# Expert phase: residual add of each token tile moved from the tile's end into the start of the next tile, with the PE's PSUM reuse wait moved to match

A Trainium2 kernel in raw Bass, reviewed for correctness before it was run.

## The reference

~~~python
import jax, jax.numpy as jnp
from jax import lax
import numpy as np
D_MODEL = 1024
BATCH = 1
SEQ = 1024
DEPTH = 1
DEC_BATCH = 1
DEC_SEQ = 256
PAST_LEN = 128
GRID_W = 64
BLOCK = 128
WINDOW = 128
ROPE_THETA = 10000.0
EPS = 1e-6
NEG_INF = -1e30
A_HEADS = 16
A_KV = 4
A_HD = 64
A_Q = A_HEADS * A_HD
A_KVW = A_KV * A_HD
B_HEADS = 8
B_KV = 2
B_HD = 128
B_Q = B_HEADS * B_HD
B_KVW = B_KV * B_HD
IN_COLS = A_Q + 2 * A_KVW + B_Q + 2 * B_KVW
IN_SPLITS = (A_Q, A_Q + A_KVW, A_Q + 2 * A_KVW, A_Q + 2 * A_KVW + B_Q, A_Q + 2 * A_KVW + B_Q + B_KVW)
N_BRANCH = 2
PK_HEADS = 8
N_KEYS = 128
N_EXPERTS = N_KEYS * N_KEYS
PK_DIM = 256
PK_HALF = PK_DIM // 2
PK_TOPK = 16
PEER_CHUNK = 128
kernel_name = 'hybrid_window_axial_peer_encoder'
def rmsnorm(x, g):
    xf = x.astype(jnp.float32)
    y = xf * lax.rsqrt(jnp.mean(xf * xf, axis=-1, keepdims=True) + EPS) * g.astype(jnp.float32)
    return y.astype(x.dtype)
def rope_cos_sin(pos, dim):
    inv = ROPE_THETA ** (-jnp.arange(0, dim, 2, dtype=jnp.float32) / dim)
    ang = pos.astype(jnp.float32)[:, None] * inv[None, :]
    ang = jnp.concatenate([ang, ang], axis=-1)
    return jnp.cos(ang), jnp.sin(ang)
def apply_rope(x, cos, sin):
    half = x.shape[-1] // 2
    rot = jnp.concatenate([-x[..., half:], x[..., :half]], axis=-1)
    return x * cos[None, :, None, :] + rot * sin[None, :, None, :]
def window_attention(q, k, v, sink):
    B, S = q.shape[0], q.shape[1]
    nb = S // BLOCK
    G = A_HEADS // A_KV
    qb = q.reshape(B, nb, BLOCK, A_KV, G, A_HD).transpose(1, 0, 2, 3, 4, 5)
    pad = ((0, 0), (BLOCK, BLOCK), (0, 0), (0, 0))
    kp = jnp.pad(k, pad)
    vp = jnp.pad(v, pad)
    scale = A_HD ** -0.5
    sink_b = sink.astype(jnp.float32).reshape(A_KV, G)[None, :, :, None, None]
    def one_block(args):
        i, qi = args
        start = i * BLOCK
        kb = lax.dynamic_slice_in_dim(kp, start, 3 * BLOCK, axis=1)
        vb = lax.dynamic_slice_in_dim(vp, start, 3 * BLOCK, axis=1)
        s = jnp.einsum('bqkgd,bjkd->bkgqj', qi, kb).astype(jnp.float32) * scale
        qpos = start + jnp.arange(BLOCK)
        kpos = start - BLOCK + jnp.arange(3 * BLOCK)
        mask = (jnp.abs(qpos[:, None] - kpos[None, :]) <= WINDOW) & (kpos[None, :] >= 0) & (kpos[None, :] < S)
        s = jnp.where(mask[None, None, None], s, NEG_INF)
        sk = jnp.broadcast_to(sink_b, s.shape[:-1] + (1,))
        p = jax.nn.softmax(jnp.concatenate([s, sk], axis=-1), axis=-1)[..., :-1]
        return jnp.einsum('bkgqj,bjkd->bqkgd', p.astype(vb.dtype), vb)
    o = lax.map(one_block, (jnp.arange(nb), qb))
    return o.transpose(1, 0, 2, 3, 4, 5).reshape(B, S, A_Q)
def dense_attention(q, k, v):
    B, S = q.shape[0], q.shape[1]
    nb = S // BLOCK
    G = B_HEADS // B_KV
    qb = q.reshape(B, nb, BLOCK, B_KV, G, B_HD).transpose(1, 0, 2, 3, 4, 5)
    scale = B_HD ** -0.5
    def one_block(qi):
        s = jnp.einsum('bqkgd,bjkd->bkgqj', qi, k).astype(jnp.float32) * scale
        p = jax.nn.softmax(s, axis=-1)
        return jnp.einsum('bkgqj,bjkd->bqkgd', p.astype(v.dtype), v)
    o = lax.map(one_block, qb)
    return o.transpose(1, 0, 2, 3, 4, 5).reshape(B, S, B_Q)
def parallel_mixer(h, w_in, w_gate, b_gate, sink, q_norm_g, k_norm_g, w_oa, w_ob, w_out):
    B, S, _ = h.shape
    proj = jnp.einsum('bsd,dc->bsc', h, w_in)
    qa, ka, va, qb, kb, vb = jnp.split(proj, IN_SPLITS, axis=-1)
    qa = qa.reshape(B, S, A_HEADS, A_HD)
    ka = ka.reshape(B, S, A_KV, A_HD)
    va = va.reshape(B, S, A_KV, A_HD)
    cos_a, sin_a = rope_cos_sin(jnp.arange(S), A_HD)
    oa = window_attention(apply_rope(qa, cos_a, sin_a), apply_rope(ka, cos_a, sin_a), va, sink)
    qb = rmsnorm(qb.reshape(B, S, B_HEADS, B_HD), q_norm_g)
    kb = rmsnorm(kb.reshape(B, S, B_KV, B_HD), k_norm_g)
    vb = vb.reshape(B, S, B_KV, B_HD)
    rows = S // GRID_W
    row = jnp.repeat(jnp.arange(rows), GRID_W)
    col = jnp.tile(jnp.arange(GRID_W), rows)
    half = B_HD // 2
    cr, sr = rope_cos_sin(row, half)
    cc, sc = rope_cos_sin(col, half)
    qb = jnp.concatenate([apply_rope(qb[..., :half], cr, sr), apply_rope(qb[..., half:], cc, sc)], axis=-1)
    kb = jnp.concatenate([apply_rope(kb[..., :half], cr, sr), apply_rope(kb[..., half:], cc, sc)], axis=-1)
    ob = dense_attention(qb, kb, vb)
    gates = jax.nn.sigmoid((jnp.einsum('bsd,dc->bsc', h, w_gate) + b_gate).astype(jnp.float32))
    ga, gb = jnp.split(gates, N_BRANCH, axis=-1)
    ya = jnp.einsum('bsc,cd->bsd', oa, w_oa).astype(jnp.float32)
    yb = jnp.einsum('bsc,cd->bsd', ob, w_ob).astype(jnp.float32)
    merged = (ga * ya + gb * yb).astype(h.dtype)
    return jnp.einsum('bsd,de->bse', merged, w_out)
def peer(h, w_query, sub_keys, expert_u, expert_v):
    B, S, D = h.shape
    T = B * S
    hc = h.reshape(T // PEER_CHUNK, PEER_CHUNK, D)
    def one_chunk(xc):
        qry = jnp.einsum('cd,dq->cq', xc, w_query).reshape(PEER_CHUNK, PK_HEADS, 2, PK_HALF)
        sc = jnp.einsum('chpd,hpnd->chpn', qry, sub_keys).astype(jnp.float32)
        s_top, i_top = lax.top_k(sc, PK_TOPK)
        cand = (s_top[:, :, 0, :, None] + s_top[:, :, 1, None, :]).reshape(PEER_CHUNK, PK_HEADS, PK_TOPK * PK_TOPK)
        cand_idx = (i_top[:, :, 0, :, None] * N_KEYS + i_top[:, :, 1, None, :]).reshape(PEER_CHUNK, PK_HEADS, PK_TOPK * PK_TOPK)
        best_s, pos = lax.top_k(cand, PK_TOPK)
        idx = jnp.take_along_axis(cand_idx, pos, axis=-1)
        g = jax.nn.softmax(best_s, axis=-1)
        u = expert_u[idx]
        v = expert_v[idx]
        act = jax.nn.gelu(jnp.einsum('chkd,cd->chk', u, xc).astype(jnp.float32), approximate=False)
        return jnp.einsum('chk,chkd->cd', (g * act).astype(v.dtype), v)
    out = lax.map(one_chunk, hc)
    return out.reshape(B, S, D)
def trunk(x, g_mix, w_in, w_gate, b_gate, sink, q_norm_g, k_norm_g, w_oa, w_ob, w_out,
          g_ffn, w_query, sub_keys, expert_u, expert_v, g_final):
    for l in range(DEPTH):
        h = rmsnorm(x, g_mix[l])
        x = x + parallel_mixer(h, w_in[l], w_gate[l], b_gate[l], sink[l], q_norm_g[l], k_norm_g[l],
                               w_oa[l], w_ob[l], w_out[l])
        h = rmsnorm(x, g_ffn[l])
        x = x + peer(h, w_query[l], sub_keys[l], expert_u[l], expert_v[l])
    return rmsnorm(x, g_final)
def setup_inputs(seed: int = 0) -> dict:
    key = jax.random.key(seed)
    ks = jax.random.split(key, 20)
    f32 = jnp.float32
    D = D_MODEL
    def nrm(k, shape, scale):
        return jax.random.normal(k, shape, f32) * scale
    return {
        'x_prompt': nrm(ks[0], (BATCH, SEQ, D), 1.0),
        'x_sample': nrm(ks[1], (DEC_BATCH, DEC_SEQ, D), 1.0),
        'g_mix': 1.0 + nrm(ks[2], (DEPTH, D), 0.02),
        'w_in': nrm(ks[3], (DEPTH, D, IN_COLS), D ** -0.5),
        'w_gate': nrm(ks[4], (DEPTH, D, N_BRANCH * D), D ** -0.5),
        'b_gate': nrm(ks[5], (DEPTH, N_BRANCH * D), 0.02),
        'sink': nrm(ks[6], (DEPTH, A_HEADS), 0.5),
        'q_norm_g': 1.0 + nrm(ks[7], (DEPTH, B_HD), 0.02),
        'k_norm_g': 1.0 + nrm(ks[8], (DEPTH, B_HD), 0.02),
        'w_oa': nrm(ks[9], (DEPTH, A_Q, D), A_Q ** -0.5),
        'w_ob': nrm(ks[10], (DEPTH, B_Q, D), B_Q ** -0.5),
        'w_out': nrm(ks[11], (DEPTH, D, D), D ** -0.5),
        'g_ffn': 1.0 + nrm(ks[12], (DEPTH, D), 0.02),
        'w_query': nrm(ks[13], (DEPTH, D, PK_HEADS * PK_DIM), D ** -0.5),
        'sub_keys': nrm(ks[14], (DEPTH, PK_HEADS, 2, N_KEYS, PK_HALF), PK_HALF ** -0.5),
        'expert_u': nrm(ks[15], (DEPTH, N_EXPERTS, D), D ** -0.5),
        'expert_v': nrm(ks[16], (DEPTH, N_EXPERTS, D), PK_HEADS ** -0.5),
        'g_final': 1.0 + nrm(ks[17], (D,), 0.02),
    }
def reference(x_prompt, x_sample, g_mix, w_in, w_gate, b_gate, sink, q_norm_g, k_norm_g, w_oa, w_ob, w_out,
              g_ffn, w_query, sub_keys, expert_u, expert_v, g_final):
    y_prompt = trunk(x_prompt, g_mix, w_in, w_gate, b_gate, sink, q_norm_g, k_norm_g, w_oa, w_ob, w_out,
                     g_ffn, w_query, sub_keys, expert_u, expert_v, g_final)
    y_sample = trunk(x_sample, g_mix, w_in, w_gate, b_gate, sink, q_norm_g, k_norm_g, w_oa, w_ob, w_out,
                     g_ffn, w_query, sub_keys, expert_u, expert_v, g_final)
    return (y_prompt, y_sample)
_drawn_inputs = setup_inputs
def setup_inputs(seed=0):
    import zlib
    import numpy as np
    out = dict(_drawn_inputs(seed))
    spreads = {}
    factors = {'g_mix': 4.646,
     'b_gate': 8.0,
     'sink': 8.0,
     'q_norm_g': 8.0,
     'k_norm_g': 8.0,
     'g_final': 8.251,
     'g_ffn': 8.0}
    for name, (base, spread) in spreads.items():
        noise = np.random.default_rng([zlib.crc32(name.encode()), seed]).standard_normal(out[name].shape)
        drawn = base * np.exp(spread * noise) if base else spread * noise
        out[name] = __import__('jax').numpy.asarray(drawn.astype(out[name].dtype))
    for name, factor in factors.items():
        out[name] = (out[name] * factor).astype(out[name].dtype)
    return out
~~~

## The kernel before

This version passed the check below.

Parts that the change does not touch are left out, as marked.

~~~python
import concourse.bass as bass
from concourse import mybir
from contextlib import ExitStack
F32 = mybir.dt.float32
F32R = mybir.dt.float32r
I32 = mybir.dt.int32
U32 = mybir.dt.uint32
ALU = mybir.AluOpType
ACT = mybir.ActivationFunctionType
AXX = mybir.AxisListType.X
P = 128
D = 1024
KD = D // P
SAMPLE, PROMPT = 256, 1024
TOK = SAMPLE + PROMPT
NT = TOK // P
ST = SAMPLE // P
PT_ = PROMPT // P
AH, AKV, AD = 16, 4, 64
BH, BKV, BD = 8, 2, 128
A_SCALE = AD ** -0.5
B_SCALE = BD ** -0.5
QA, KA, VA, QB, KB, VB, GATE = 0, 1024, 1280, 1536, 2560, 2816, 3072
COLS = GATE + 2 * D
CW = 512
EPS = 1e-6
NEG = -1e30
ROPE_W = 2 * AD + 2 * BD
HEADS, KEYS, TOPK = 8, 128, 16
SLOTS = HEADS * TOPK
Q = 32
# ... lines 32 to 51 left out
class Mem:
    def __init__(self, nc, ctx, sems, tag):
        self.nc, self.ctx, self.sems, self.tag = nc, ctx, sems, tag
    def sb(self, name, shape, dt=F32):
        return self.ctx.enter_context(self.nc.sbuf_tensor(f"{self.tag}_{name}", shape, dt))
    def ps(self, name, shape, dt=F32):
        return self.ctx.enter_context(self.nc.psum_tensor(f"{self.tag}_{name}", shape, dt))
    def sem(self, name):
        handle = self.nc.alloc_semaphore(name=f"{self.tag}_{name}")
# ... lines 61 to 67 left out
class Background:
    RING = 4
# ... lines 70 to 95 left out
    def store(self, sp, tile, out):
        sp.wait_ge(self.y_ready, tile + 1)
        sp.dma_start(out[tile * P:(tile + 1) * P, :], self.place[:, 3, :]).then_inc(self.stored, 16)
        sp.wait_ge(self.stored, 16 * (tile + 1))
    def gather(self, pool, tile, at, count, column):
        for k in range(count):
            if k % 2 == 0:
                pool.wait_ge(self.used, at.i * (at.per // 2) + ((at.base + k) // 2 + 1))
                pool.sem_inc(self.passed, 1)
            self.nc.gpsimd.indirect_dma_start(
                out=self.ring[:, k % self.RING, :], out_offset=None, in_=self.experts,
                in_offset=bass.IndirectOffsetOnAxis(ap=column(k), axis=0)).then_inc(self.row_ld[k % self.RING], 16)
    def gather_window(self, pool, tile, b, at, windows, count=8):
        cols = bass.ds(at(0) - tile * SLOTS, count)
        self.nc.gpsimd.tensor_copy(self.window[:, b, 0:count], self.idx[:, cols]).then_inc(self.window_set, 1)
        pool.wait_ge(self.window_set, windows(1))
        self.gather(pool, tile, at, count, lambda k: self.window[:, b, k:k + 1])
# ... lines 113 to 145 left out
    def finish(self, dve, link, tile):
# ... lines 147 to 153 left out
        nc.vector.scalar_tensor_tensor(place[:, 3, :], place[:, 2, :], stat[:, 2:3], place[:, 1, :],
                                       ALU.mult, ALU.mult).then_inc(self.y_ready, 1)
    def gelu(self, act, at, k):
        act.wait_ge(self.dotted, at(k + 2))
# ... lines 158 to 167 left out
def phase_project(nc, sems, tag, nt, x, g_mix, w_all, ident_d, proj, bg=None, x2=None, out=None):
    with ExitStack() as ctx:
# ... lines 170 to 173 left out
        WB = 2 if nt == 2 else 1
# ... lines 175 to 197 left out
        CHUNKS = COLS // CW
        BODY, TAIL = 24, 16
# ... lines 200 to 275 left out
        with nc.Block() as block:
            @block.sync
            def _(sp):
                if bg:
                    bg.load(sp, 0)
                def chunk(c, b, more):
                    if more:
                        sp.wait_ge(w_lo_ready, c(1))
# ... lines 284 to 301 left out
            def _(act):
                act.sem_inc(staged[0], 2)
                def split(b, c):
                    act.wait_ge(w_ld[b % WB], c(1) * 16 if WB == 1 else c.i * 16 + (c.base // 2 + 1) * 16)
                    nc.scalar.copy(w_hi[:, b, :, :], w[:, b % WB, :, :]).then_inc(w_hi_ready, 1)
                def chunk(c, b, more, slots):
                    for t in range(nt):
                        u = b * nt + t
# ... lines 310 to 325 left out
                for b in range(2):
                    chunk(At(0, 2, CHUNKS - 2 + b), b, not b, At(0, TAIL, (CHUNKS // 2 - 1) * BODY + b * TAIL) if bg else None)
                if bg:
                    bg.square_root(act, 0)
            @block.vector
            def _(dve):
# ... lines 332 to 335 left out
                def split(b, c):
                    dve.wait_ge(w_hi_ready, c(1))
                    nc.vector.tensor_tensor(w_lo[:, b, :, :], w[:, b % WB, :, :], w_hi[:, b, :, :].bitcast(F32),
                                            ALU.subtract).then_inc(w_lo_ready, 1)
                def chunk(c, b, more, slots):
                    for t in range(nt):
                        u = b * nt + t
# ... lines 343 to 346 left out
                        for i in hooks(t, slots.per if slots else 0):
                            bg.dots(dve, slots, 2 * i)
                            bg.add(dve, link, 0, slots, 2 * i)
                        if WB == 1 and t == 1 and more:
                            split(1 - b, At(c.i, 2, c.base + 1))
                    if WB == 2 and c.base < CHUNKS - 2:
                        split(b, At(c.i, 2, c.base + 2))
                for c in range(WB):
# ... lines 355 to 362 left out
                for b in range(2):
                    chunk(At(0, 2, CHUNKS - 2 + b), b, not b, At(0, TAIL, (CHUNKS // 2 - 1) * BODY + b * TAIL) if bg else None)
                if bg:
                    bg.finish(dve, link, 0)
# ... lines 367 to 372 left out
            def _(pe):
                with pe.Fori(0, CHUNKS // 2) as j:
                    for b in range(2):
                        pe.wait_ge(w_lo_ready, j * 2 + (b + 1))
                        for t in range(nt):
                            u = b * nt + t
                            pe.wait_ge(staged[u % 2], j * nt + (u // 2 + 1))
                            for k in range(KD):
                                cols = slice(t * P, (t + 1) * P)
                                for n, (h, v) in enumerate(((hT_hi, w_hi), (hT_hi, w_lo), (hT_lo, w_hi))):
                                    last = nc.tensor.matmul(acc[:, u % 4, :], h[:, k, cols], v[:, b, k, :],
                                                            start=(k == 0 and n == 0), stop=(k == KD - 1 and n == 2))
                            last.then_inc(mm_tile, 1)
def rope_steps(e, link, out, x, tmp, cos, sin, heads, sections):
# ... lines 387 to 400 left out
def phase_attend(nc, sems, tag, nt, proj, rope, masks, sink, q_norm_g, k_norm_g, ident_d, mixed, bg=None):
    with ExitStack() as ctx:
        m = Mem(nc, ctx, sems, tag)
        BQK = 1280
        NB = BQK // BD
# ... lines 406 to 416 left out
        with ExitStack() as kctx:
# ... lines 418 to 425 left out
            KRA = AKV * 2 * P
# ... lines 427 to 526 left out
        NH = AH + BH
        nk = nt
        FILLS = 4 + AH + BH * -(-nk // 4) + 4
        SW = 3 * P + 1
# ... lines 531 to 540 left out
        O = m.sb("O", [P, 2 * D])
        OT = m.sb("OT", [P, 2 * D])
        S = m.ps("S", [P, 4 * 512])
# ... lines 544 to 558 left out
        AHEAD = 3
        DOTS = [8, 10, 12, 14, 18, 18, 19, 19]
        GELUS = [15, 20]
        ADDS = [16, 16, 17, 17, 21, 21, 22, 22]
        def steps():
            done = 0
            for k in range(NH + 1):
                upto = min(k + AHEAD, AH - 1) if k + 1 < AH else k + 1
                while k < NH and done <= min(upto, NH - 1):
                    yield "scores", done
                    done += 1
# ... lines 570 to 578 left out
        LAST = {7: 0, 15: 1, 19: 2, 23: 3}
        FIRST = {0: 0, 8: 1, 16: 2, 20: 3}
# ... lines 581 to 596 left out
        def pairs(e, body, first=False, last=False):
# ... lines 598 to 601 left out
            if hi > lo:
                with e.Fori(0, hi - lo) as j:
                    body(j, lo)
            if last and n > lo:
                body(0, n - 1)
        def rope_a(e, link, n, b, tmp):
# ... lines 608 to 615 left out
        with nc.Block() as block:
            @block.sync
            def _(sp):
# ... lines 619 to 627 left out
                def pair(j, p):
                    last_pair = p == nt // 2 - 1
                    for b in range(2):
# ... lines 631 to 634 left out
                        sp.dma_start(mixed[bass.ds(n(0) * P, P), :], OT[:]).then_inc(ot_stored, 16)
                        if not last_pair:
                            load(b, n(2) * P)
                pairs(sp, pair, last=True)
                sp.wait_ge(ot_stored, 16 * (nt + 1))
            @block.gpsimd
            def _(pool):
# ... lines 642 to 645 left out
                def pair(j, p):
                    link.enter(j, 10 if p else 6)
                    for b in range(2):
                        n = At(j, 2, 2 * p + b)
                        pool.wait_ge(q_ld[b], j * 48 + 48 * (p + 1))
                        if p == 0 and b == 0:
                            rope_a(nc.gpsimd, link, n, b, qtmp[:]).then_inc(q_ready, 1)
                            pool.wait_ge(q_ready, 1)
# ... lines 654 to 666 left out
            def _(act):
                act.sem_inc(t_free[0], 1)
                def pair(j, p):
                    for b in range(2):
# ... lines 671 to 679 left out
                        for stage, k in steps():
# ... lines 681 to 689 left out
                            elif stage == "spread":
                                move(p_moves(k))
                                if bg and k in GELUS:
                                    bg.gelu4(act, At(j, 16, SLOTS + 16 * p + 8 * b), 4 * GELUS.index(k))
                        act.wait_ge(ot_stored, n(1) * 16)
# ... lines 695 to 697 left out
            def _(dve):
# ... lines 699 to 701 left out
                def pair(j, p):
                    link.enter(j, 2 * (NH + 4) + (2 * len(ADDS) if bg else 0))
                    for b in range(2):
# ... lines 705 to 715 left out
                        for stage, k in steps():
                            if stage == "scores" and k < AH:
                                dve.wait_ge(s_full, head(k + 1))
                                if k >= 4:
# ... lines 720 to 731 left out
                            elif stage == "spread":
                                move(p_moves(k))
                            if bg and stage == "spread":
                                at = At(j, 16, SLOTS + 16 * p + 8 * b)
                                for s in range(8):
                                    if DOTS[s] == k:
                                        bg.dot_of(dve, at, s // 2 * 2, s % 2)
                                for s in range(8):
                                    if ADDS[s] == k:
                                        bg.add_of(dve, link, 1, at, s // 2 * 2, s % 2)
                            if stage == "values" and k in LAST:
                                w = LAST[k]
                                hs = slice(8 * w, 8 * w + 8) if w < 2 else slice(4 * w + 8, 4 * w + 12)
# ... lines 745 to 760 left out
            def _(pe):
                def pair(j, p):
                    for b in range(2):
# ... lines 764 to 771 left out
                        pe.wait_ge(q_ready, n(1))
                        if p == 0 and b == 0:
                            pe.wait_ge(first_b_ready, 1)
                        for u, src, dst in q_moves():
# ... lines 776 to 780 left out
                        for stage, k in steps():
                            if stage == "scores":
                                if k < AH and k % 8 == 0:
                                    moved(k // 8)
                                if k >= AH and k % 4 == 0:
                                    moved(2 + (k - AH) // 4)
                                if k >= 4:
# ... lines 788 to 839 left out
def phase_merge(nc, sems, tag, nt, x, mixed, proj, b_gate, w_oa, w_ob, w_out, ident_d, x2, bg=None, x2_sample=None, out=None):
    with ExitStack() as ctx:
# ... lines 842 to 852 left out
        Y = m.ps("Y", [P, 2, D])
        tb = m.ps("tb", [P, D])
        Z = m.ps("Z", [P, D])
# ... lines 856 to 869 left out
        HALF = SLOTS + 8 * nt
        def before(n):
            return At(n.i, 16, HALF + 8 * n.base - (4 if n.per == 2 and n.base else 0))
        def after(n):
            return At(n.i, 16, HALF + 8 * n.base + (4 if n.base == nt - 1 else 8))
# ... lines 875 to 888 left out
        with nc.Block() as block:
            @block.sync
            def _(sp):
# ... lines 892 to 907 left out
                load_x(1, P)
                def tile(n, b, more):
                    if more:
                        sp.wait_ge(merged_ready, n(1))
                        load(b, n(2) * P)
                    sp.wait_ge(res_ready, n(1 + 1))
                    sp.dma_start(x2[bass.ds(n(0) * P, P), :], res[:]).then_inc(res_stored, 16)
                    if more:
                        load_x(b, n(2) * P)
                if nt > 2:
# ... lines 918 to 943 left out
            def _(act):
                act.sem_inc(mT_ready, 1)
                def sigmoid(n, b):
                    act.wait_ge(biased, n(1))
                    nc.scalar.activation(gate[:, b, :], gate[:, b, :], ACT.Sigmoid).then_inc(gated, 1)
                    if bg:
                        bg.gelu(act, before(n), 0)
                        if n.base == 0:
                            bg.gelu(act, before(n), 2)
                def spread(n, b):
                    act.wait_ge(m_transposed, n(1 + 1))
                    nc.scalar.copy(mT[:], tb[:]).then_inc(mT_ready, 1)
                    if bg:
                        if n.base < nt - 1:
                            bg.gelu(act, before(At(n.i, 2, n.base + 1)), 2)
                        for k in (0, 2):
                            bg.gelu(act, after(n), k)
# ... lines 961 to 964 left out
            def _(dve):
# ... lines 966 to 968 left out
                def gates(n, b):
                    dve.wait_ge(gated, n(1))
                    for h in range(2):
                        cols = slice(h * 512, h * 512 + 512)
                        if bg:
                            bg.dots(dve, before(n), 2 * h)
                        for br in range(2):
                            dve.wait_ge(y_full, n.i * 8 + (n.base * 4 + 2 * h + br + 1))
# ... lines 977 to 989 left out
                        if bg:
                            bg.add(dve, link, 1, before(n), 2 * h)
                    dve.wait_ge(merged_ready, n(1))
                def residual(n, b):
# ... lines 994 to 1036 left out
def phase_experts(nc, sems, tag, nt, x2, g_ffn, w_query, sub_keys, experts, g_final, ident_d, iota_d, fold_d, unfold_d, out, kept=None):
    with ExitStack() as ctx:
        m = Mem(nc, ctx, sems, tag)
        RING = 8
        PAIR = 2
        STEPS = SLOTS // PAIR
        BACK = RING // PAIR
# ... lines 1044 to 1072 left out
        NQ = P // Q
# ... lines 1074 to 1080 left out
        acc = m.ps("acc", [P, NQ, 512])
        parts_ready, unfolded, pe_passed = m.sem("parts_ready"), m.sem("unfolded"), m.sem("pe_passed")
        const_ld, eps_set = m.sem("const_ld"), m.sem("eps_set")
        gffn_ld, ident_ld = m.sem("gffn_ld"), m.sem("ident_ld")
        w_ld = [m.sem(f"w_ld{i}") for i in range(4)]
        xn_ld, xr_ld = m.sem("xn_ld"), m.sem("xr_ld")
        root, h_ready, h_transposed, hT_ready = (m.sem(n) for n in ("root", "h_ready", "h_transposed", "hT_ready"))
        q_full, s_full = m.sem("q_full"), m.sem("s_full")
# ... lines 1089 to 1093 left out
        used = m.sem("used")
        y_ready = m.sem("y_ready")
        root2, yo_ready = m.sem("root2"), m.sem("yo_ready")
        out_stored = m.sem("out_stored")
# ... lines 1098 to 1101 left out
        HALF = HEADS // 2
        extra = 0 if kept else 1
        Q0, QS = 6, 6
        def head_at(step, lag):
            h, off = divmod(step - Q0 - lag, QS)
            return h if off == 0 and 0 <= h < HEADS else None
        def tiles(e, prologue, tile, link=None, per=0):
            for n in range(nt if kept else 1):
# ... lines 1110 to 1122 left out
        def source(n):
            return xr if kept and n.base else xn
        def mul(n, k, c):
            return n.i * (n.per * k) + (n.base * k + c)
        with nc.Block() as block:
            @block.sync
            def _(sp):
                sp.dma_start(xn[:], x2[0:P, :]).then_inc(xn_ld, 16)
                if kept:
                    sp.dma_start(xr[:], x2[P:2 * P, :]).then_inc(xr_ld, 16)
                sp.dma_start(gffn[:], g_ffn.broadcast_to([P, D])).then_inc(gffn_ld, 16)
                sp.dma_start(ident[:], ident_d).then_inc(ident_ld, 16)
# ... lines 1135 to 1141 left out
                def keep():
# ... lines 1143 to 1150 left out
                    sp.wait_ge(g_stored, 16 * nt)
                def tile(n, more, before):
                    if more:
                        sp.wait_ge(h_ready, n(1))
                        sp.dma_start(xn[:], x2[bass.ds(n(1) * P, P), :]).then_inc(xn_ld, 16)
                    sp.wait_ge(y_ready, n(1))
                    sp.dma_start(xr[:], x2[bass.ds(n(0) * P, P), :]).then_inc(xr_ld, 16)
                    if before:
                        store(n(-1), n(0))
                def store(t, count):
                    sp.wait_ge(yo_ready, count)
                    sp.dma_start(out[bass.ds(t * P, P), :], yo[:]).then_inc(out_stored, 16)
                if kept:
# ... lines 1164 to 1169 left out
            def _(pool):
# ... lines 1171 to 1173 left out
                def rows(n, column):
                    for s in range(SLOTS):
                        if n.base == 0 and s % TOPK == 0:
                            pool.wait_ge(heads_chosen, s // TOPK + 1)
                        if s % PAIR == 0:
                            pool.wait_ge(used, mul(n, STEPS, s // PAIR + 1))
                            pool.sem_inc(pool_passed, 1)
                        nc.gpsimd.indirect_dma_start(
# ... lines 1182 to 1194 left out
            def _(act):
                link = Chain(act, act_chain)
                def norm(n):
                    if kept and n.base:
                        act.wait_ge(xr_ld, 16)
                        act.wait_ge(h_ready, 1)
                    else:
                        act.wait_ge(xn_ld, mul(n, 16, 16))
                    link(nc.scalar.activation(sqj, source(n)[:], ACT.Square, accum_out=stat[:, 0:1]))
                    nc.scalar.activation(stat[:, 1:2], stat[:, 0:1], ACT.Sqrt, bias=eps[:], scale=1.0 / D).then_inc(root, 1)
# ... lines 1205 to 1207 left out
                def spread_q(n, h):
                    act.wait_ge(q_full, mul(n, HEADS, h + 1))
                    nc.scalar.copy(qT[:, h % 2, :], qp[:, h % 2, 0:2 * P]).then_inc(q_ready, 1)
                def expo_some(hs, count):
                    act.wait_ge(best_ready, count)
                    nc.scalar.activation(soft[:, hs, :], soft[:, hs, :], ACT.Exp).then_inc(exp_ready, 1)
                def expo(n):
                    expo_some(slice(0, HEADS), n(1 + extra))
                def first(n):
# ... lines 1217 to 1221 left out
                    EARLY = 2
                    if n.base == 0:
                        spread_h(n)
                    for h in range(EARLY if n.base else 0, HEADS):
                        if not kept and h == HEADS - EARLY:
                            expo_some(slice(0, HALF), 1)
                        spread_q(n, h)
                    if not kept:
                        return
                    if kept and n.base + 1 < nt:
                        spread_h(At(0, 1, n.base + 1))
                        for h in range(EARLY):
                            spread_q(At(0, 1, n.base + 1), h)
                    expo(n)
                def tile(n, more, before):
                    nxt = At(n.i, 1, n.base + 1)
                    for g in range(STEPS + 1):
                        if g == 4 and not before:
                            expo_some(slice(HALF, HEADS), 2)
                        if g < STEPS:
                            act.wait_ge(dotted, mul(n, SLOTS, PAIR * (g + 1)))
                            c = slice(PAIR * g, PAIR * (g + 1))
                            nc.scalar.activation(ge[:, c], dot[:, c], ACT.Gelu).then_inc(gelued, 1)
                        if g >= 1:
                            act.wait_ge(weighted, mul(n, STEPS, g))
                            act.wait_ge(used, mul(n, STEPS, g - 2 + BACK))
                            for c in range(PAIR):
                                s = PAIR * (g - 1) + c
                                last = nc.scalar.activation(diag[:, (g - 1) % 2, c, :], fold[:], ACT.Copy, scale=wgt[:, s:s + 1])
                            last.then_inc(diag_ready, 1)
                        if more:
                            if g == 0:
                                if before:
                                    act.wait_ge(unfolded, n(0))
                                norm(nxt)
                            if g == 5:
                                spread_h(nxt)
                            if (h := head_at(g, 2)) is not None:
                                spread_q(nxt, h)
                            if g == 59:
                                expo(nxt)
                        if before and g == 2:
                            norm_y(n(1))
                    act.wait_ge(used, mul(n, STEPS, STEPS + BACK))
                    if before:
                        act.wait_ge(yo_ready, n(0))
                    nc.scalar.copy(parts, acc[:]).then_inc(parts_ready, 1)
                def norm_y(count):
                    act.wait_ge(y_ready, count)
                    link(nc.scalar.activation(sqj, y, ACT.Square, accum_out=stat[:, 3:4]))
                    nc.scalar.activation(stat[:, 4:5], stat[:, 3:4], ACT.Sqrt, bias=eps[:], scale=1.0 / D).then_inc(root2, 1)
                tiles(act, first, tile, link, 2)
                if not kept:
                    norm_y(nt + 1)
            @block.vector
            def _(dve):
# ... lines 1278 to 1297 left out
                def choose(n, heads, part):
                    if part == 0:
                        dve.wait_ge(s_full, mul(n, HEADS, heads[-1] + 1))
                        dve.sem_inc(dve_passed, 1)
                        top16([(top[:, h, p, :], topi[:, h, p, :], sc[:, h % 2, p * P:(p + 1) * P], rest[:, h % 2, p, :])
# ... lines 1303 to 1344 left out
                def soften_some(hs):
                    nc.vector.tensor_tensor(soft[:, hs, :], best[:, hs, :],
                                            best[:, hs, 0:1].to_broadcast([P, hs.stop - hs.start, TOPK]),
                                            ALU.subtract).then_inc(best_ready, 1)
                def gates_some(hs, g, count):
                    dve.wait_ge(exp_ready, count)
                    link(nc.vector.reduce_sum(ssum[:, hs], soft[:, hs, :], AXX))
                    link(nc.vector.reciprocal(ssum[:, hs], ssum[:, hs]))
# ... lines 1353 to 1359 left out
                def first(n):
                    if n.base == 0:
                        dve.sem_inc(used, BACK)
                        dve.sem_inc(s_free, 2)
                        dve.sem_inc(y_ready, 1)
                        nc.vector.memset(eps[:], EPS).then_inc(eps_set, 1)
                        dve.wait_ge(gffn_ld, 16)
# ... lines 1367 to 1369 left out
                    for heads in ((0,), (1,), (2, 3), (4, 5), (6, 7))[:None if kept else 3]:
                        choose_all(n, heads)
                    if not kept:
                        soften_some(slice(0, HALF))
                        gates_some(slice(0, HALF), g_now, 1)
                        return
                    soften(n)
                    if kept and n.base:
                        dve.wait_ge(g_stored, 16 * n.base)
                        dve.sem_inc(dve_passed, 1)
                    gates(n)
                    if kept:
                        dve.sem_inc(kept_ready, 1)
                def tile(n, more, before):
                    nxt = At(n.i, 1, n.base + 1)
                    last = nc.vector.tensor_copy(h_now[:], h_next[:, 0, :])
                    if before:
                        last = nc.vector.tensor_copy(g_now[:], g_next[:])
                    link(last)
                    for g in range(STEPS + 1):
                        if g >= 1:
                            dve.wait_ge(gelued, mul(n, STEPS, g))
                            c = slice(PAIR * (g - 1), PAIR * g)
                            nc.vector.tensor_tensor(wgt[:, c], ge[:, c], g_now[:, c], ALU.mult).then_inc(weighted, 1)
                        if g < STEPS:
                            for s in range(PAIR * g, PAIR * (g + 1)):
                                dve.wait_ge(row_ld[s % RING], mul(n, 16 * SLOTS // RING, 16 * (s // RING + 1)))
                                if s >= 2:
                                    dve.wait_ge(dotted, mul(n, SLOTS, s - 1))
                                nc.vector.tensor_tensor_reduce(
                                    out=junk[:, s % 2, :], in0=ring[:, s % RING, 0:D], in1=h_now[:], scale=1.0, scalar=0.0,
                                    op0=ALU.mult, op1=ALU.add, accum_out=dot[:, s:s + 1]).then_inc(dotted, 1)
                        if not before:
                            if g in (0, 2):
                                choose_all(n, (HALF + g, HALF + g + 1))
                            if g == 2:
                                dve.sem_inc(chosen, 1)
                                soften_some(slice(HALF, HEADS))
                            if g == 5:
                                gates_some(slice(HALF, HEADS), g_now, 2)
                        if more:
                            if g == 1:
                                norm(nxt)
                            for part, lag in enumerate((6, 8, 9)):
                                if (h := head_at(g, lag)) is not None:
                                    choose(nxt, (h,), part)
                            if g == 58:
                                soften(nxt)
                            if g == 61:
                                gates(nxt)
                        if before and g == 4:
                            norm_y(n(0), mul(n, 16, 0))
                    dve.wait_ge(xr_ld, mul(n, 16, 16))
                    dve.wait_ge(unfolded, n(1))
                    nc.vector.tensor_tensor(y, tb, xr[:], ALU.add).then_inc(y_ready, 1)
                def norm_y(count, stored):
                    dve.wait_ge(root2, count)
                    link(nc.vector.reciprocal(stat[:, 5:6], stat[:, 4:5]))
                    dve.wait_ge(out_stored, stored)
                    nc.vector.scalar_tensor_tensor(yo[:], y, stat[:, 5:6], gfin[:], ALU.mult, ALU.mult).then_inc(yo_ready, 1)
                    dve.wait_ge(yo_ready, count)
                tiles(dve, first, tile, link, 126)
                if not kept:
                    norm_y(nt, 16 * nt)
            @block.tensor
            def _(pe):
                def transpose_h(n):
                    pe.wait_ge(h_ready, n(1))
                    for k in range(KD):
                        last = nc.tensor.transpose(tb[:, k * P:(k + 1) * P], h_next[:, which(n), k * P:(k + 1) * P], ident[:])
                    last.then_inc(h_transposed, 1)
                def query(n, h, p):
                    if p == 0:
                        if h == 0:
                            pe.wait_ge(hT_ready, n(1))
                        pe.wait_ge(q_ready, mul(n, HEADS, h + 1))
                    for k in range(KD):
                        last = nc.tensor.matmul(qp[:, h % 2, p * P:(p + 1) * P], wq[:, k, (2 * h + p) * P:(2 * h + p + 1) * P],
                                                hT[:, k * P:(k + 1) * P], start=(k == 0), stop=(k == KD - 1))
                    if p == 1:
                        last.then_inc(q_full, 1)
                def scores(n, h):
                    pe.wait_ge(q_ready, mul(n, HEADS, h + 1 + 2))
                    pe.wait_ge(s_free, mul(n, HEADS, h + 1))
                    for p in range(2):
                        last = nc.tensor.matmul(sc[:, h % 2, p * P:(p + 1) * P], qT[:, h % 2, p * P:(p + 1) * P],
                                                keys[:, 2 * h + p, :], start=True, stop=True)
                    last.then_inc(s_full, 1)
                def first(n):
                    pe.wait_ge(ident_ld, 16)
                    transpose_h(n)
                    for h in range(HEADS):
                        if h % 2 == 0:
                            pe.wait_ge(w_ld[h // 2], 16)
                        query(n, h, 0)
                        query(n, h, 1)
                        if h == 0:
                            pe.wait_ge(const_ld, 5 * 16)
                        if h != 1:
                            scores(n, max(h - 1, 0))
                    scores(n, HEADS - 1)
                def tile(n, more, before):
                    nxt = At(n.i, 1, n.base + 1)
                    pe.wait_ge(y_ready, n(1))
                    for g in range(STEPS + 1):
                        if g >= 1:
                            pe.wait_ge(diag_ready, mul(n, STEPS, g))
                            pe.sem_inc(pe_passed, 1)
                            for half in range(2):
                                for c in range(PAIR):
                                    s = PAIR * (g - 1) + c
                                    for rows in range(NQ):
                                        k, at = slice(Q * rows, Q * rows + Q), Q * (2 * half + c)
                                        last = nc.tensor.matmul(acc[at:at + Q, rows, :], diag[k, (g - 1) % 2, c, :],
                                                                ring[k, s % RING, D + half * 512:D + half * 512 + 512],
                                                                start=(g == 1), stop=(g == STEPS))
                            last.then_inc(used, 1)
                        if more:
                            if g == 4:
                                transpose_h(nxt)
                            for p in range(2):
                                if (h := head_at(g, p)) is not None:
                                    query(nxt, h, p)
                            if (h := head_at(g, 4)) is not None:
                                scores(nxt, h)
                    pe.wait_ge(parts_ready, n(1))
                    pe.sem_inc(pe_passed, 1)
                    for half in range(2):
                        for rows in range(NQ):
                            last = nc.tensor.matmul(tb[Q * rows:Q * rows + Q, half * 512:half * 512 + 512],
                                                    unfold[:, half, :], parts[:, rows, :], start=True, stop=True)
                    last.then_inc(unfolded, 1)
                tiles(pe, first, tile)
def build(nc, x, g_mix, w_all, b_gate, sink, q_norm_g, k_norm_g, w_oa, w_ob, w_out, g_ffn, w_query,
          sub_keys, experts, g_final, rope, masks, ident, iota, fold, unfold, out):
    def scratch(name, shape):
        return nc.dram_tensor(name, shape, F32, kind="Internal").ap()
    proj, mixed, x2 = scratch("proj_dram", (TOK, COLS)), scratch("mixed_dram", (TOK, 2 * D)), scratch("x2_dram", (TOK, D))
    kept = (scratch("kept_h_dram", (SAMPLE, D)), nc.dram_tensor("kept_idx_dram", (SAMPLE, SLOTS), I32, kind="Internal").ap(),
            scratch("kept_g_dram", (SAMPLE, SLOTS)))
    def of(ap, prompt):
        return ap[SAMPLE:, :] if prompt else ap[0:SAMPLE, :]
    for prompt in (False, True):
        tag, nt = ("prompt", PT_) if prompt else ("sample", ST)
        x_, proj_, mixed_, x2_, out_, rope_, masks_ = [of(ap, prompt) for ap in (x, proj, mixed, x2, out, rope, masks)]
        sems = []
        with ExitStack() as back:
            bg = Background(nc, Mem(nc, back, sems, "bg"), kept, experts, g_final) if prompt else None
            phase_project(nc, sems, tag + "_proj", nt, x_, g_mix, w_all, ident, proj_, bg, of(x2, False), of(out, False))
            phase_attend(nc, sems, tag + "_att", nt, proj_, rope_, masks_, sink, q_norm_g, k_norm_g, ident, mixed_, bg)
            phase_merge(nc, sems, tag + "_mrg", nt, x_, mixed_, proj_, b_gate, w_oa, w_ob, w_out, ident, x2_, bg,
                        of(x2, False), of(out, False))
        phase_experts(nc, sems, tag + "_exp", nt, x2_, g_ffn, w_query, sub_keys, experts, g_final, ident, iota, fold, unfold, out_,
                      None if prompt else kept)
        if not prompt:
            release(nc, sems)
def kernel(x_prompt, x_sample, g_mix, w_in, w_gate, b_gate, sink, q_norm_g, k_norm_g, w_oa, w_ob, w_out,
           g_ffn, w_query, sub_keys, expert_u, expert_v, g_final):
    import numpy as np
    import concourse.bacc as bacc
    from concourse.bass_utils import run_bass_kernel_spmd
    def rope_tables(pos, dim):
        inv = (np.float64(10000.0) ** (-np.arange(0, dim, 2) / dim)).astype(np.float32)
        ang = pos.astype(np.float32)[:, None] * inv[None, :]
        return np.concatenate([np.cos(ang)] * 2, -1), np.concatenate([-np.sin(ang), np.sin(ang)], -1)
    pos = np.concatenate([np.arange(SAMPLE), np.arange(PROMPT)])
    cos_a, sin_a = rope_tables(pos, AD)
    cos_r, sin_r = rope_tables(pos // 64, BD // 2)
    cos_c, sin_c = rope_tables(pos % 64, BD // 2)
    rope = np.concatenate([cos_a, sin_a, cos_r, cos_c, sin_r, sin_c], -1).astype(np.float32)
    masks = np.zeros((NT, P, 3 * P), np.float32)
    q, k = np.arange(P)[:, None], np.arange(3 * P)[None, :] - P
    for t in range(NT):
        first, last = t in (0, ST), t in (ST - 1, NT - 1)
        ok = (np.abs(q - k) <= P) & ((k >= 0) | (not first)) & ((k < P) | (not last))
        masks[t] = np.where(ok, 0.0, NEG / A_SCALE)
    masks = masks.reshape(TOK, 3 * P)
    fold = np.tile(np.eye(Q, dtype=np.float32), (P // Q, 1))
# ... lines 1548 to 1563 left out
    for name, a in arrays.items():
        a = np.ascontiguousarray(a)
        ins[f"in_{name}_dram"] = a
        args.append(nc.dram_tensor(f"in_{name}_dram", a.shape, F32, kind="ExternalInput").ap())
    args.append(nc.dram_tensor("out_0_dram", (TOK, D), F32, kind="ExternalOutput").ap())
# ... lines 1569 to 1572 left out
~~~

## The change

At the end of each token tile the Vector engine used to stall until the PE had unfolded the expert sum into `tb`, and the PE then stalled at the start of the next tile until `y = tb + xr` was done. The change defers that add to step `g == 1` of the next tile, so the Vector engine can start the next tile's dot products while the tail of the previous tile drains. The PE now waits on `y_ready` only where it next overwrites `tb`: before `transpose_h(nxt)`, or before the unfold in the last tile, which has no transpose. After the last tile a trailing `add_x(nt, 16 * nt)` handles the final tile.

~~~diff
--- before.py
+++ after.py
@@ -1416,12 +1416,15 @@
                             if g == 58:
                                 soften(nxt)
                             if g == 61:
                                 gates(nxt)
+                        if before and g == 1:
+                            add_x(n(0), mul(n, 16, 0))
                         if before and g == 4:
                             norm_y(n(0), mul(n, 16, 0))
-                    dve.wait_ge(xr_ld, mul(n, 16, 16))
-                    dve.wait_ge(unfolded, n(1))
+                def add_x(count, loaded):
+                    dve.wait_ge(xr_ld, loaded)
+                    dve.wait_ge(unfolded, count)
                     nc.vector.tensor_tensor(y, tb, xr[:], ALU.add).then_inc(y_ready, 1)
                 def norm_y(count, stored):
                     dve.wait_ge(root2, count)
                     link(nc.vector.reciprocal(stat[:, 5:6], stat[:, 4:5]))
@@ -1429,8 +1432,9 @@
                     nc.vector.scalar_tensor_tensor(yo[:], y, stat[:, 5:6], gfin[:], ALU.mult, ALU.mult).then_inc(yo_ready, 1)
                     dve.wait_ge(yo_ready, count)
                 tiles(dve, first, tile, link, 126)
                 if not kept:
+                    add_x(nt, 16 * nt)
                     norm_y(nt, 16 * nt)
             @block.tensor
             def _(pe):
                 def transpose_h(n):
@@ -1469,9 +1473,8 @@
                             scores(n, max(h - 1, 0))
                     scores(n, HEADS - 1)
                 def tile(n, more, before):
                     nxt = At(n.i, 1, n.base + 1)
-                    pe.wait_ge(y_ready, n(1))
                     for g in range(STEPS + 1):
                         if g >= 1:
                             pe.wait_ge(diag_ready, mul(n, STEPS, g))
                             pe.sem_inc(pe_passed, 1)
@@ -1485,14 +1488,17 @@
                                                                 start=(g == 1), stop=(g == STEPS))
                             last.then_inc(used, 1)
                         if more:
                             if g == 4:
+                                pe.wait_ge(y_ready, n(1))
                                 transpose_h(nxt)
                             for p in range(2):
                                 if (h := head_at(g, p)) is not None:
                                     query(nxt, h, p)
                             if (h := head_at(g, 4)) is not None:
                                 scores(nxt, h)
+                    if not more:
+                        pe.wait_ge(y_ready, n(1))
                     pe.wait_ge(parts_ready, n(1))
                     pe.sem_inc(pe_passed, 1)
                     for half in range(2):
                         for rows in range(NQ):
~~~

## The check

The check is the build for the chip, then a run in the instruction-level simulator with its race detector on. The run must end, and the outputs must be finite and agree with the reference within bounds. The ways it can end:

A. it passes
B. a data race: two accesses to the same memory (SBUF, PSUM or DRAM) that nothing orders, a PSUM bank conflict among them
C. a semaphore race: a wait that different increments can meet, or an increment or clear that is not ordered with a wait and can change what the wait sees
D. deadlock or hang: instructions wait on each other for ever, whether the build finds the cycle, the simulator stops, or the run times out
E. NaN or inf turns up in an output or on the way
F. wrong values: finite, but they differ from the reference by more than the check allows
G. a read of memory that was never written or still holds another tile's data, or an access out of bounds
H. the build refuses the kernel: no space, an operand or instruction that the hardware rules do not allow, or a check of the builder such as low-precision accumulation
I. the chip stops the program with an error

## The review, before the run

`tile` is traced for the prompt phase (`kept` is None, nt = 8). The sample phase gains nothing, because the trailing `add_x` sits under `if not kept`.

**`tb` (PSUM).** The PE unfold of tile n-1 writes it, and `last.then_inc(unfolded, 1)` publishes it. The deferred add in tile n waits `unfolded >= n(0) = n`, which is exactly tiles 0..n-1.
- The next writer is `transpose_h(nxt)` at g == 4, now behind `pe.wait_ge(y_ready, n(1))`.
- y_ready starts at 1 from `first`, and the add for tile n-1 raises it to n+1, which matches.
- In the last tile the next writer is the unfold itself. It is covered by `if not more: pe.wait_ge(y_ready, n(1))`: 1 + 7 adds = 8 = n(1).
- ScalarE's read of `tb` in `spread_h` follows the transposes, and `query` waits `hT_ready`, so the later unfold is safe.
- Between unfold and add, the PE writes only `acc`, which is a separate tensor. The skill's PSUM page requires engines to be ordered per bank and quadrant, and that holds here. If `tb` shares banks with `qp` or `sc`, their first use in the tile is g >= 6, after the new wait.

**`acc`.** Without the wait at the top of the tile, the PE may enter g == 1 sooner. It has already waited `parts_ready, n(1)` in the previous tile, so ScalarE's copy out of `acc` is finished before `start=(g == 1)`.

**`parts`, `y`, `sqj`.** This place deserves the least trust, because the allocations are not shown. The Vector engine no longer waits for `unfolded` before the next tile's dots write `junk`. If `parts` overlapped `junk`, this would be a race.
- The waits point elsewhere. ScalarE waits `unfolded` before `norm` writes `sqj`, and waits `yo_ready` before writing `parts`.
- So `parts` (4 × 512 words) looks like `sqj` plus `y`, at 1024 words each, which leaves `junk` separate.
- `sqj` and `y` must be disjoint: ScalarE's `norm_y` reads `y` and writes `sqj`, and the Vector engine still reads `y` after `root2`.
- `y` is written after `unfolded`. It is read by ScalarE after `y_ready, n(1)` at g == 2, and by the Vector engine after `root2` at g == 4. The previous `y` reader was closed by `dve.wait_ge(yo_ready, count)`.

**`xr`.** SP loads tile n after `y_ready >= n+1`, so the add for n-1 has already read the old contents. The add waits `mul(n, 16, 0)` = 16n, which is n completed loads. The next load cannot start before that add, so no two loads share `xr_ld` in flight.

**Deadlock, tile n.**
- Vector g = 0 needs only gathered rows. Vector g = 1 needs ScalarE's g = 0 work (`gelued`, `root`), the old unfold and the old `xr`.
- ScalarE g = 0 needs `dotted` 2, the old unfold and `xn`. ScalarE g = 2 waits on the add, which the Vector engine issued at g = 1.
- The PE waits on the add at g = 4. Ring slots 8 and 9 need `used` from PE g = 1, which no longer waits for `y_ready`.
- SP order is `xn`, `xr`, then store n-1. `yo_ready` n comes at Vector g = 4, and the next `xn` load is needed only in tile n+1.

No cycle exists.

**Semaphore races.** The next `y_ready` increment needs `unfolded` n+1 and a new `xr_ld`. Those follow the waits of the PE, ScalarE (through `parts_ready`) and SP. The next `unfolded` increment follows the PE's `y_ready` wait, hence the Vector engine's own wait.

**Chain counts.** `add_x` does not call `link`, so 126 and 2 remain right.

**Tail.** `add_x(nt, 16 * nt)` expects 8 loads and 8 unfolds. The final `norm_y(nt + 1)` on ScalarE expects 1 + 8. Both match, and `root2` reaches 8 from seven in-tile calls plus the last one.

**Other cross-tile buffers.**
- `h_next` is rewritten after `choose` saw `s_full`, which follows the transposes.
- `wgt`, `ge` and `dot` are ordered by `gelued` and `dotted`.
- `ring` is ordered by `used` and `row_ld`.

**Build and numerics.** `add_x` is defined before `tiles` runs. The instruction, shapes and dtypes are unchanged, with one PSUM input as before. The arithmetic is identical.

Chances: A 0.90, B 0.05, C 0.01, D 0.02, E 0.003, F 0.007, G 0.004, H 0.004, I 0.002.

Forecast: A.

## The result

The version failed with a data race.

~~~text
RaceCondition: Single-core race (core 0)
WRITE(prompt_exp_g_now) without proper synchronization with prior op READ(prompt_exp_g_now) which is DVE instruction #3512, but this WRITE is only synchronized with DVE instructions through #3511.
Prior Instruction I-15185 : DVE TensorTensor wait:S[prompt_exp_gelued]>=64 out=[dt.float32@prompt_exp_wgt_set+126:[[128, 128], [1, 2]]] in=[dt.float32@prompt_exp_ge_set+126:[[128, 128], [1, 2]], dt.float32@prompt_exp_g_now_set+126:[[128, 128], [1, 2]]] op=AluOpType.mult  update:S[prompt_exp_weighted]++1
Current Instruction I-15192 : DVE TensorCopy out=[dt.float32@prompt_exp_g_now_set:[[128, 128], [1, 128]]] in=[dt.float32@prompt_exp_g_next_set:[[128, 128], [1, 128]]]  update:S[prompt_exp_chain]++1
~~~

## The repair

A later version passed the same check. Against the failing version:

~~~diff
--- before.py
+++ after.py
@@ -1376,18 +1376,21 @@
                     soften(n)
                     if kept and n.base:
                         dve.wait_ge(g_stored, 16 * n.base)
                         dve.sem_inc(dve_passed, 1)
                     gates(n)
                     if kept:
                         dve.sem_inc(kept_ready, 1)
                 def tile(n, more, before):
                     nxt = At(n.i, 1, n.base + 1)
+                    if before:
+                        dve.wait_ge(weighted, mul(n, STEPS, 0))
+                        dve.wait_ge(dotted, mul(n, SLOTS, 0))
                     last = nc.vector.tensor_copy(h_now[:], h_next[:, 0, :])
                     if before:
                         last = nc.vector.tensor_copy(g_now[:], g_next[:])
                     link(last)
                     for g in range(STEPS + 1):
                         if g >= 1:
                             dve.wait_ge(gelued, mul(n, STEPS, g))
                             c = slice(PAIR * (g - 1), PAIR * g)
                             nc.vector.tensor_tensor(wgt[:, c], ge[:, c], g_now[:, c], ALU.mult).then_inc(weighted, 1)
~~~

## Why

The fault is a write-after-read on `g_now` at the boundary between two tiles. Both instructions run on the Vector engine. The change moved away the wait that used to lie between them.

**The reader.** The prior instruction is the last gate multiply of a tile, `nc.vector.tensor_tensor(wgt[:, c], ge[:, c], g_now[:, c], ALU.mult).then_inc(weighted, 1)`. Its operands start at column 126 and span 2 columns. With `PAIR` 2 that is `PAIR * (g - 1)` = 126, so g = 64. Its wait `gelued>=64` equals `mul(n, STEPS, g)` only for the first tile.

**The writer.** The current instruction is `nc.vector.tensor_copy(g_now[:], g_next[:])` at the top of the next tile. As printed it carries no wait, only an update of the chain semaphore.

**Order before the change.** The tile ended with `dve.wait_ge(unfolded, n(1))`. For the first tile the chain is:
1. The g = 64 multiply raises `weighted` to 64.
2. ScalarE waits for that value and writes `diag`.
3. The PE's matmuls raise `used` to 68 (`BACK` 4 plus 64).
4. ScalarE waits `used` 68 and copies `acc` to `parts`.
5. The PE waits `parts_ready` and raises `unfolded` to 1.

A Vector engine that has seen `unfolded >= 1` therefore knows that its own last multiply has finished. The wait guarded `tb`, and through this chain it also guarded `g_now`.

**Order after the change.** The wait sits in `add_x`, called at `g == 1` of the next tile, after the copies. The last wait shown before the copy is `gelued >= 64`, which the multiply itself carries. ScalarE's 64th Gelu follows `dotted` 128, so that wait proves that all 128 dots are done. It proves nothing about the multiply. The last dot directly precedes the multiply in the code. This agrees with the message: synchronised through #3511, with the reader #3512.

The same reasoning explains why `h_now` is not the tensor named, although its copy comes first. Its last readers are the dots, and the `gelued` wait covers them.

**The repair.** `dve.wait_ge(weighted, mul(n, STEPS, 0))` orders the reader before the copy. In the second tile it waits for 64, and in general for 64 times the number of finished tiles. In the code shown `weighted` rises only when a multiply completes, so every such reader of the old `g_now` is finished before the copy. This is real ordering and does not merely silence the check. It also keeps the overlap, since the Vector engine waits only for its own work and not for the PE's unfold.

`dve.wait_ge(dotted, mul(n, SLOTS, 0))` protects `h_now` and the dots' scratch. By the `gelued` chain above it looks redundant. The passing run had both waits, and a version with the `weighted` wait alone is not run.

The moved `y_ready` waits on the PE, the body of `add_x` (which now holds the moved `unfolded` wait) and the trailing `add_x(nt, 16 * nt)` needed no change. They stand as they are in the version that passed.

**Not settled.** The bodies of `Chain` and `tiles` are left out, so the instructions between I-15185 and I-15192 cannot all be listed.

## On a chip

Nothing shown proves harm on a chip, and it looks unlikely. The skill's page on VectorE perf modes measures stale data for a same-engine read-after-write, says that one intervening Vector op removes it, and gives no measurement for this write-after-read; here the 1024-wide `h_now` copy lies between the reader and the writer on the same engine. The checker did not take program order on the engine, or the copy in between, as ordering, and no chip run is shown.

## The review in hindsight

The step that went wrong is the list "Other cross-tile buffers", which names `h_next`, `wgt`, `ge`, `dot` and `ring`, but neither `g_now` nor `h_now`. The review did notice that "The Vector engine no longer waits for `unfolded` before the next tile's dots write `junk`". It then followed that only into a possible overlap of `parts` and `junk`. It did not ask what the removed wait had told the Vector engine about its own earlier instructions.

Leaving the pair out amounts to assuming that two Vector instructions in program order need no semaphore. The code says otherwise: the dots wait on their own `dotted` before reusing `junk`, and `norm_y` ends with `dve.wait_ge(yo_ready, count)` on the engine's own increment.

The first Vector lines after the removed wait are the copies into `h_now` and `g_now`. Pairing each with its last reader gives two answers. For `h_now` the last dot is covered by `gelued >= 64`. For `g_now` the g = 64 multiply raises `weighted`, and no Vector wait on `weighted` exists in the code shown. That was enough to forecast B.

The tracing of `tb`, `y_ready`, `xr`, the deadlock order and the tail counts agrees with the passing version, which keeps those lines.

## What to carry to other kernels

When a wait is moved later, list every instruction that now runs before it and ask what each one drew from that wait through the whole chain, including the completion of the same engine's own earlier instructions. For each buffer rewritten at a loop boundary, find the last reader on each engine in the previous trip and name the wait that proves that reader finished. A wait that the reader itself carries cannot prove that the reader finished. One replacement to consider is a wait on the semaphore that the last reader itself raises, here `weighted`, at a count that cannot be reached without that reader.
